# A change to a kernel

A Trainium2 kernel in Tile for eight cores. Each change is traced through the code before it is run; then its result is given, and at the end why.

## The inputs

From the reference program:

~~~python
D_MODEL = 2048
BATCH = 1
SEQ = 256
DEPTH = 2
N_MIXERS = 2
NORM_EPS = 1e-6
ATT_HEADS = 16
ATT_HEAD_DIM = D_MODEL // ATT_HEADS
ATT_WIDTH = ATT_HEADS * ATT_HEAD_DIM
MOBA_BLOCK = 256
MOBA_TOPK = 3
MOBA_QCHUNK = 16
ROPE_THETA = 10000.0
MLSTM_HEADS = 8
MLSTM_V_WIDTH = 2 * D_MODEL
MLSTM_V_DIM = MLSTM_V_WIDTH // MLSTM_HEADS
MLSTM_QK_DIM = MLSTM_V_DIM // 2
MLSTM_QK_WIDTH = MLSTM_HEADS * MLSTM_QK_DIM
MLSTM_CONV = 4
MLSTM_CHUNK = 64
MLSTM_IN_WIDTH = 2 * MLSTM_QK_WIDTH + 3 * MLSTM_V_WIDTH + 2 * MLSTM_HEADS
kernel_name = "hybrid_moba_mlstm_adaln"
_drawn_inputs = setup_float32
def setup_float32(seed: int = 0) -> dict:
    key = jax.random.key(0)
    ks = jax.random.split(key, 16)
    d = D_MODEL
    n_att = (DEPTH + 1) // 2
    n_ml = DEPTH // 2
    nrm = jax.random.normal
    x = nrm(ks[0], (BATCH, SEQ, d), jnp.float32)
    c = nrm(ks[1], (BATCH, d), jnp.float32)
    norm_w = 1.0 + 0.02 * nrm(ks[2], (DEPTH, d), jnp.float32)
    ada_w = nrm(ks[3], (DEPTH, d, 3 * d), jnp.float32) * d ** -0.5
    ada_b = 0.02 * nrm(ks[4], (DEPTH, 3 * d), jnp.float32)
    att_w_in = nrm(ks[5], (n_att, d, 4 * ATT_WIDTH), jnp.float32) * d ** -0.5
    att_q_norm = 1.0 + 0.02 * nrm(ks[6], (n_att, ATT_HEAD_DIM), jnp.float32)
    att_k_norm = 1.0 + 0.02 * nrm(ks[7], (n_att, ATT_HEAD_DIM), jnp.float32)
    att_w_out = nrm(ks[8], (n_att, ATT_WIDTH, d), jnp.float32) * ATT_WIDTH ** -0.5
    mlstm_w_in = nrm(ks[9], (n_ml, d, MLSTM_IN_WIDTH), jnp.float32) * d ** -0.5
    i_bias = 0.1 * nrm(ks[10], (n_ml, MLSTM_HEADS), jnp.float32)
    f_bias = 3.0 + 3.0 * jax.random.uniform(ks[11], (n_ml, MLSTM_HEADS), jnp.float32)
    mlstm_gate_b = jnp.concatenate([i_bias, f_bias], axis=-1)
    mlstm_conv_w = nrm(ks[12], (n_ml, MLSTM_CONV, 2 * MLSTM_QK_WIDTH), jnp.float32) * MLSTM_CONV ** -0.5
    mlstm_norm_w = 1.0 + 0.02 * nrm(ks[13], (n_ml, MLSTM_V_WIDTH), jnp.float32)
    mlstm_w_out = nrm(ks[14], (n_ml, MLSTM_V_WIDTH, d), jnp.float32) * MLSTM_V_WIDTH ** -0.5
    return {"x": x, "c": c, "norm_w": norm_w, "ada_w": ada_w, "ada_b": ada_b,
            "att_w_in": att_w_in, "att_q_norm": att_q_norm, "att_k_norm": att_k_norm,
            "att_w_out": att_w_out, "mlstm_w_in": mlstm_w_in, "mlstm_gate_b": mlstm_gate_b,
            "mlstm_conv_w": mlstm_conv_w, "mlstm_norm_w": mlstm_norm_w, "mlstm_w_out": mlstm_w_out}
def setup_float32(seed=0):
    import zlib
    import numpy as np
    out = dict(_drawn_inputs(seed))
    spreads = {}
    factors = {'norm_w': 6.063, 'att_q_norm': 8.0, 'att_k_norm': 8.0, 'mlstm_norm_w': 8.0}
    for name, (base, spread) in spreads.items():
        noise = np.random.default_rng([zlib.crc32(name.encode()), seed]).standard_normal(out[name].shape)
        drawn = base * np.exp(spread * noise) if base else spread * noise
        out[name] = __import__('jax').numpy.asarray(drawn.astype(out[name].dtype))
    for name, factor in factors.items():
        out[name] = (out[name] * factor).astype(out[name].dtype)
    return out
def setup_inputs():
    return {k: jnp.asarray(v).astype(jnp.bfloat16) for k, v in setup_float32(0).items()}
~~~

## The kernel

This version passes the check below.

~~~python
import numpy as np
import concourse.bass as bass
import concourse.masks as masks
from concourse import mybir
G8 = [list(range(8))]
BF, FP, F32 = mybir.dt.bfloat16, mybir.dt.float16, mybir.dt.float32
AF = mybir.ActivationFunctionType
OP = mybir.AluOpType
AX = mybir.AxisListType
EPS = 1e-6
SYNC = mybir.DependencyInfo(mybir.DependencyClass.Sync, mybir.DependencyReason.DATA)
def input_shard_spec():
    ax = ("core_a", "core_b", "hbm")
    return {"att_w_out": (None, None, ax), "mlstm_w_out": (None, None, ax)}
def _rope_tables():
    half = 64
    inv = 10000.0 ** (-np.arange(half, dtype=np.float32) / half)
    ang = np.arange(256, dtype=np.float32)[:, None] * inv[None, :].astype(np.float32)
    cos, sin = np.cos(ang), np.sin(ang)
    t = np.concatenate([cos, sin], -1).astype(np.float32)
    return np.ascontiguousarray(t.reshape(2, 128, 128).transpose(1, 0, 2))
def kernel(tc, ins, outs):
    nc = tc.nc
    V, S, T, P = nc.vector, nc.scalar, nc.tensor, nc.gpsimd
    pid = nc.sync.partition_id()
    out = outs[0]
    pools = []
    def pool(**k):
        p = (tc.psum_pool if k.pop("ps", False) else tc.sbuf_pool)(**k)
        pools.append(p)
        return p.__enter__()
    cp = pool(name="cp", bufs=1)
    wp = pool(name="wp", bufs=1)
    ap_ = pool(name="ap", bufs=1)
    tp = pool(name="tp", bufs=2)
    psA = pool(name="psA", bufs=4, ps=True)
    psB = pool(name="psB", bufs=4, ps=True)
    def acc():
        return psA.tile([128, 512], F32, name="acc", tag="acc")
    def pm(shape, dt=F32):
        return psB.tile(shape, dt, name="pm", tag="pm")
    identb = cp.tile([128, 128], BF, name="identb")
    masks.make_identity(nc, identb[:])
    identh = cp.tile([128, 128], FP, name="identh")
    masks.make_identity(nc, identh[:])
    ident = cp.tile([128, 128], F32, name="ident")
    masks.make_identity(nc, ident[:])
    maskb = cp.tile([128, 128], BF, name="maskb")
    masks.make_causal_mask(nc, maskb[:], -1e30)
    triU = cp.tile([128, 128], F32, name="triU")
    masks.make_upper_triangular(nc, triU[:], 1.0, True)
    ones = cp.tile([128, 128], F32, name="ones")
    V.memset(ones[:], 1.0)
    onesm = cp.tile([8, 128], F32, name="onesm")
    V.memset(onesm[:], 1.0 / 2048.0)
    onesb = cp.tile([128, 2], BF, name="onesb")
    V.memset(onesb[:], 1.0)
    onesr = cp.tile([1, 128], BF, name="onesr")
    V.memset(onesr[:], 1.0)
    zb = cp.tile([128, 512], BF, name="zb")
    V.memset(zb[:], 0.0)
    e10 = cp.tile([1, 2], BF, name="e10")
    V.memset(e10[:], 0.0)
    V.memset(e10[:, 0:1], 1.0)
    epst = cp.tile([128, 1], F32, name="epst")
    V.memset(epst[:], EPS)
    onet = cp.tile([128, 1], F32, name="onet")
    V.memset(onet[:], 1.0)
    S.preload_act_table_set("natural_log_exp_and_others")
    DEPTH = 4
    loads = []
    def load(o, i, depth=DEPTH):
        ld = nc.sync.dma_start(out=o, in_=i)
        if len(loads) >= depth:
            tc.add_manual_dep(ld.ins, loads[-depth].ins.name, SYNC, reason="pace")
        loads.append(ld)
    def small(o, i):
        nc.sync.dma_start(out=o, in_=i)
    xv = ins["x"][0].rearrange("(h p) c -> p h c", p=128)
    xt = ap_.tile([128, 2, 2048], BF, name="xt", tag="x8a")
    S.dma_start(out=xt[:, 0], in_=xv[:, 0])
    sm = cp.tile([48, 128], BF, name="sm")
    S.dma_start(out=sm[0:16], in_=ins["c"].rearrange("o (k p) -> (o k) p", p=128))
    S.dma_start(out=sm[16:48], in_=ins["norm_w"].rearrange("l (k p) -> (l k) p", p=128))
    adab = cp.tile([1, 2, 3, 256], BF, name="adab")
    qkr = cp.tile([1, 2, 128], BF, name="qkr")
    cw = cp.tile([8, 256], BF, name="cw")
    pidP = nc.gpsimd.partition_id()
    for g in range(2):
        P.dma_start(out=cw[4 * g : 4 * g + 4], in_=ins["mlstm_conv_w"][0][:, bass.ds(pidP * 256 + 2048 * g, 256)])
    P.dma_start(out=qkr[:, 0], in_=ins["att_q_norm"][:])
    P.dma_start(out=qkr[:, 1], in_=ins["att_k_norm"][:])
    ada = [ins["ada_w"][l].rearrange("(kt p) (g c) -> p kt g c", p=128, g=3) for l in range(2)]
    ass = [None, None]
    adg = [None, None]
    rope = tp.tile([128, 2, 128], F32, name="rope", bufs=1)
    early = [
        (rope[:], nc.inline_tensor(_rope_tables(), name="rope_tab")[:]),
        (adab[:], ins["ada_b"].rearrange("l (g c) -> l g c", g=3)[:, :, bass.ds(pid * 256, 256)].unsqueeze(0)),
    ]
    def load_ass(l):
        ass[l] = wp.tile([128, 16, 2, 256], BF, name="ass", tag="ass")
        for k in range(0, 16, 4):
            for g in range(2):
                load(ass[l][:, k : k + 4, g], ada[l][:, k : k + 4, g, bass.ds(pid * 256, 256)])
                if early and (k, g) > (0, 0):
                    small(*early.pop(0))
    def load_adg(l):
        adg[l] = wp.tile([128, 16, 256], BF, name="adg", tag="adg")
        for k in range(0, 16, 4):
            load(adg[l][:, k : k + 4], ada[l][:, k : k + 4, 2, bass.ds(pid * 256, 256)], 3)
    load_ass(0)
    load(xt[:, 1], xv[:, 1])
    w1a = wp.tile([128, 16, 2, 256], BF, name="w1a", tag="w1a")
    w1b = wp.tile([128, 16, 2, 256], BF, name="w1b", tag="w1b")
    w1v = ins["att_w_in"][0].rearrange("(kt p) (g c) -> p kt g c", p=128, g=4)
    nwr = cp.tile([1, 512], BF, name="nwr")
    gbr = cp.tile([128, 16], BF, name="gbr")
    oh = cp.tile([128, 8], F32, name="oh")
    xs = ap_.tile([128, 2, 256], BF, name="xs")
    smalls = [
        (oh[:], nc.inline_tensor(np.eye(8, dtype=np.float32).reshape(64), name="eye8")[bass.ds(pid * 8, 8)].partition_broadcast(128)),
        (gbr[:], ins["mlstm_gate_b"][0].partition_broadcast(128)),
        (nwr[:], ins["mlstm_norm_w"][:, bass.ds(pid * 512, 512)]),
    ]
    pieces = [(w1a, k, g, g) for k in range(0, 16, 4) for g in range(2)]
    pieces += [(w1b, k, g, 2 + g) for g in (1, 0) for k in range(0, 16, 4)]
    for n, (w, k, g, c) in enumerate(pieces):
        load(w[:, k : k + 4, g], w1v[:, k : k + 4, c, bass.ds(pid * 256, 256)], 3 if n < 4 else DEPTH)
        if smalls and n > 4:
            small(*smalls.pop(0))
    wo1 = wp.tile([128, 16, 256], BF, name="wo1")
    wo1v = ins["att_w_out"][0].rearrange("(kt p) c -> p kt c", p=128)
    for k in range(0, 16, 4):
        load(wo1[:, k : k + 4], wo1v[:, k : k + 4], 3)
    load_adg(0)
    small(xs[:], ins["x"][0].rearrange("(h p) c -> p h c", p=128)[:, :, bass.ds(pid * 256, 256)])
    load_ass(1)
    w2v = ins["mlstm_w_in"][0].rearrange("(kt p) c -> p kt c", p=128)
    wg = wp.tile([128, 16, 16], BF, name="wg")
    w2qk = wp.tile([128, 16, 512], BF, name="w2qk")
    w2v_ = wp.tile([128, 16, 512], BF, name="w2v")
    w2o = wp.tile([128, 16, 512], BF, name="w2o", tag="ass")
    w2z = wp.tile([128, 16, 512], BF, name="w2z", tag="w1a")
    def load_tok(n, w):
        for k in range(16):
            load(w[:, k : k + 1], w2v[:, k : k + 1, bass.ds(pid * 512 + 4096 * (n + 1), 512)], (1, 2, 3, 4)[k] if n == 0 and k < 4 else 6)
    load_tok(0, w2v_)
    load(wg[:], w2v[:, :, 16384:16400])
    for s in range(2):
        for k in range(0, 16, 2):
            load(w2qk[:, k : k + 2, s * 256 : s * 256 + 256], w2v[:, k : k + 2, bass.ds(pid * 256 + s * 2048, 256)], 6)
    load_tok(1, w2o)
    load_tok(2, w2z)
    load_adg(1)
    wo2 = wp.tile([128, 32, 256], BF, name="wo2", tag="w1b")
    wo2v = ins["mlstm_w_out"][0].rearrange("(kt p) c -> p kt c", p=128)
    for k in range(0, 32, 4):
        load(wo2[:, k : k + 4], wo2v[:, k : k + 4])
    def rsqrt(o, i, n, tmp):
        S.activation(tmp, i, AF.Ln, bias=epst[0 : i.shape[0]], scale=1.0 / n)
        return S.activation(o, tmp, AF.Exp, scale=-0.5)
    def gather(*groups):
        outs_ = [d for g in groups for d, _, _ in g]
        with tc.collective(replica_groups=G8, shared_outs=outs_, sems=len(groups)) as cc:
            ns = []
            for g, recv in zip(groups, cc.sems):
                n = 0
                for d, s, pat in g:
                    n += cc.remote_dma_broadcast_einops(d, s, remote_sem=recv, repeat=pat)
                ns.append(n)
            for g, recv, n in zip(groups, cc.sems, ns):
                cc.wait_inc(recv, n, acquire=[d for d, _, _ in g])
    cT = cp.tile([128, 48], F32, name="cT")
    ce = cp.tile([128, 16], F32, name="ce")
    ch = cp.tile([128, 16, 2], BF, name="ch")
    def c_prep():
        pt = pm([128, 48], BF)
        T.transpose(pt[:], sm[:], identb[0:48, 0:48])
        V.tensor_copy(cT[:], pt[:])
        S.activation(ce[:], cT[:, 0:16], AF.Exp, scale=-1.0)
        V.tensor_scalar_add(ce[:], ce[:], 1.0)
        V.reciprocal(ce[:], ce[:])
        V.tensor_mul(ce[:], ce[:], cT[:, 0:16])
        V.tensor_copy(ch[:, :, 0], ce[:])
        V.tensor_sub(ch[:, :, 1], ce[:], ch[:, :, 0])
    def ada_begin(nj, bias):
        ps = pm([128, nj, 2])
        T.matmul(ps[:], lhsT=zb[:, 0:128], rhs=zb[:, 0 : 2 * nj], start=True, stop=False, skip_group_check=True)
        for j in range(nj):
            T.matmul(ps[:, j], lhsT=bias(j), rhs=e10[:], start=False, stop=False, skip_group_check=True)
        return ps
    def ada_part(ps, w, nj, k0, k1):
        for kt in range(k0, k1):
            for j in range(nj):
                T.matmul(ps[:, j], lhsT=w(kt, j), rhs=ch[:, kt], start=False, stop=(kt == 15), skip_group_check=True)
    def ada_end(ps, nj):
        o = tp.tile([128, nj], F32, name="adac", tag="adac%d" % nj, bufs=2)
        V.tensor_reduce(o[:], ps[:], AX.X, OP.add)
        return o
    def ss_w(l):
        return lambda kt, j: ass[l][:, kt, j // 2, (j % 2) * 128 : (j % 2) * 128 + 128]
    def ss_begin(l):
        return ada_begin(4, lambda j: adab[:, l, j // 2, (j % 2) * 128 : (j % 2) * 128 + 128])
    def mod_end(l, ps):
        c = ada_end(ps, 4)
        allr = ap_.tile([128, 8, 4], F32, name="mall%d" % l)
        return allr, (allr[:], c[:], "R p f -> S p R f")
    def mod_cols(l, allr):
        a = cp.tile([128, 8, 2], F32, name="a%d" % l)
        V.scalar_tensor_tensor(
            a[:], allr[:, :, 2:4], 1.0, cT[:, 16 + 16 * l : 32 + 16 * l].rearrange("p (r j) -> p r j", j=2), OP.add, OP.mult
        )
        sh = cp.tile([128, 8, 2], F32, name="sh%d" % l)
        V.tensor_copy(sh[:], allr[:, :, 0:2])
        return a[:].rearrange("p r j -> p (r j)"), sh[:].rearrange("p r j -> p (r j)")
    def mod_gate(l):
        ps = ada_begin(2, lambda j: adab[:, l, 2, j * 128 : j * 128 + 128])
        ada_part(ps, lambda kt, j: adg[l][:, kt, j * 128 : j * 128 + 128], 2, 0, 16)
        return ada_end(ps, 2)
    xnT = ap_.tile([128, 16, 256], FP, name="xnT", tag="x8c")
    ssx = cp.tile([128, 2], F32, name="ssx")
    rsx = cp.tile([128, 2], F32, name="rsx")
    rtx = cp.tile([128, 2], F32, name="rtx")
    xns = [None, None]
    def xprep_sq(h):
        xn = ap_.tile([128, 2048], FP, name="xn%d" % h, tag="xn", bufs=2)
        S.activation(xn[:], xt[:, h], AF.Square, accum_out=ssx[:, h : h + 1])
        rsqrt(rsx[:, h : h + 1], ssx[:, h : h + 1], 2048, rtx[:, h : h + 1])
    def xprep_n(h):
        xns[h] = ap_.tile([128, 2048], FP, name="xnn%d" % h, tag="xn", bufs=2)
        V.tensor_scalar_mul(xns[h][:], xt[:, h], rsx[:, h : h + 1])
    def xtr(h, b):
        p = pm([128, 8, 128], FP)
        for k in range(8):
            T.transpose(p[:, k], xns[h][:, (b * 8 + k) * 128 : (b * 8 + k) * 128 + 128], identh[:])
        if h == 0 and b == 0:
            V.tensor_copy(xnT[:, 0:8, 0:128], p[:])
        elif h == 1:
            V.tensor_copy(xnT[:, b * 8 : b * 8 + 4, 128:256], p[:, 0:4])
            S.copy(xnT[:, b * 8 + 4 : b * 8 + 8, 128:256], p[:, 4:8])
        else:
            for c in range(0, 8, 4):
                S.copy(xnT[:, b * 8 + c : b * 8 + c + 4, h * 128 : h * 128 + 128], p[:, c : c + 4])
    hT = ap_.tile([128, 16, 256], FP, name="hT", tag="x8d")
    def h_norm(h, kts, e):
        c = slice(h * 128, h * 128 + 128)
        for kt in kts:
            if e == "A":
                S.activation(hT[:, kt, c], xnT[:, kt, c], AF.Identity, bias=sh0[:, kt : kt + 1], scale=a0[:, kt : kt + 1])
            else:
                (V if e == "V" else P).tensor_scalar(hT[:, kt, c], xnT[:, kt, c], a0[:, kt : kt + 1], sh0[:, kt : kt + 1], OP.mult, OP.add)
    qkw = cp.tile([128, 2, 128], F32, name="qkw")
    rC = [cp.tile([128, 2, 128], F32, name="rC%d" % h) for h in range(2)]
    rS = [cp.tile([128, 2, 128], F32, name="rS%d" % h) for h in range(2)]
    def rope_prep():
        p = pm([128, 256])
        T.matmul(p[:], lhsT=onesr[:], rhs=qkr[:].rearrange("o a d -> o (a d)"), start=True, stop=True)
        S.copy(qkw[:].rearrange("p a d -> p (a d)"), p[:])
    def rope_tab(h):
        co = rope[:, h, 0:64].unsqueeze(1).to_broadcast([128, 2, 64])
        si = rope[:, h, 64:128].unsqueeze(1).to_broadcast([128, 2, 64])
        for a in range(2):
            P.tensor_tensor(rC[h][:, a].rearrange("p (u d) -> p u d", u=2), co, qkw[:, a].rearrange("p (u d) -> p u d", u=2), OP.mult)
        P.tensor_tensor(rS[h][:, :, 0:64], si, qkw[:, :, 64:128], OP.mult)
        P.tensor_tensor(rS[h][:, :, 64:128], si, qkw[:, :, 0:64], OP.mult)
    xT = ap_.tile([128, 2, 256], BF, name="xT")
    def x_tr():
        p = pm([128, 2, 256], BF)
        for j in range(2):
            for h in range(2):
                T.transpose(p[:, j, h * 128 : h * 128 + 128], xs[:, h, j * 128 : j * 128 + 128], identb[:])
        V.tensor_copy(xT[:], p[:])
    def proj1(p, w, h, k0, k1):
        for kt in range(k0, k1):
            T.matmul(p, lhsT=hT[:, kt, h * 128 : h * 128 + 128], rhs=w(kt), start=kt == 0, stop=kt == 15)
    qkT, vS, szs, Prs, rss, PTs, pos = [[None, None] for _ in range(7)]
    SCL = 128.0**-0.5
    OT = [ap_.tile([128, 8, 2, 128], FP, name="OT%d" % h, tag="OT%d" % h) for h in range(2)]
    srqs = [None, None]
    def a_qk(h, pqk):
        qs = tp.tile([128, 4, 128], F32, name="qs", tag="b2", bufs=5)
        S.copy(qs[:].rearrange("p i d -> p (i d)"), pqk[:])
        ssq = tp.tile([128, 4], F32, name="ssq")
        rq = tp.tile([128, 4], F32, name="rq")
        rt = tp.tile([128, 4], F32, name="rt")
        junk = tp.tile([128, 128], BF, name="junk")
        for i in range(4):
            S.activation(junk[:], qs[:, i], AF.Square, accum_out=ssq[:, i : i + 1])
        rsqrt(rq[:], ssq[:], 128, rt[:])
        return qs, rq
    def a_qku(h, qs, rq):
        u1 = tp.tile([128, 4, 128], F32, name="u1", tag="b2", bufs=5)
        u2 = tp.tile([128, 4, 128], F32, name="u2", tag="b2", bufs=5)
        def v5(x):
            return x.rearrange("p (a i) d -> p a i d", a=2)
        def b5(x):
            return x.unsqueeze(2).to_broadcast([128, 2, 2, x.shape[-1]])
        V.tensor_tensor(v5(u1[:]), v5(qs[:]), b5(rC[h][:]), OP.mult)
        V.tensor_tensor(v5(u2[:, :, 0:64]), v5(qs[:, :, 64:128]), b5(rS[h][:, :, 0:64]), OP.mult)
        V.tensor_tensor(v5(u2[:, :, 64:128]), v5(qs[:, :, 0:64]), b5(rS[h][:, :, 64:128]), OP.mult)
        V.tensor_tensor(u1[:, 2:4, 0:64], u1[:, 2:4, 0:64], u2[:, 2:4, 0:64], OP.subtract)
        V.tensor_tensor(u1[:, 2:4, 64:128], u1[:, 2:4, 64:128], u2[:, 2:4, 64:128], OP.add)
        qu = tp.tile([128, 2, 128], FP, name="qu", bufs=1)
        V.tensor_tensor(qu[:, :, 0:64], u1[:, 0:2, 0:64], u2[:, 0:2, 0:64], OP.subtract)
        V.tensor_tensor(qu[:, :, 64:128], u1[:, 0:2, 64:128], u2[:, 0:2, 64:128], OP.add)
        srq = tp.tile([128, 2], F32, name="srq")
        kn = tp.tile([128, 2, 128], FP, name="kn", bufs=1)
        for i in range(2):
            S.activation(kn[:, i], u1[:, 2 + i], AF.Copy, scale=rq[:, 2 + i : 3 + i])
        V.tensor_scalar_mul(srq[:], rq[:, 0:2], SCL)
        srqs[h] = srq
        return qu, kn
    def a_tq(h, qn):
        pT = pm([128, 4, 128], FP)
        for i in range(4):
            T.transpose(pT[:, i], qn[i // 2][:, i % 2], identh[:])
        qkT[h] = ap_.tile([128, 4, 128], FP, name="qkT%d" % h)
        V.tensor_copy(qkT[h][:], pT[:])
    def a_s(h):
        nk = (h + 1) * 128
        pS = pm([128, 2, nk])
        for i in range(2):
            for kb in range(h + 1):
                r = pS[:, i, kb * 128 : kb * 128 + 128]
                if kb == h:
                    T.matmul(r, lhsT=identb[:], rhs=maskb[:], start=True, stop=False, skip_group_check=True)
                T.matmul(r, lhsT=qkT[h][:, i], rhs=qkT[kb][:, 2 + i], start=kb != h, stop=True, skip_group_check=True)
        nm = tp.tile([128, 2], F32, name="nm")
        V.tensor_reduce(nm[:], pS[:], AX.X, OP.max, negate=True)
        V.tensor_tensor(nm[:], nm[:], srqs[h][:], OP.mult)
        Pr = tp.tile([128, 2, 256], FP, name="Pr", bufs=1)
        rs = tp.tile([128, 2], F32, name="rs")
        for i in range(2):
            S.activation(Pr[:, i, 0:nk], pS[:, i], AF.Exp, bias=nm[:, i : i + 1], scale=srqs[h][:, i : i + 1], accum_out=rs[:, i : i + 1])
        Prs[h], rss[h] = Pr, rs
    def a_pt(h):
        pP = pm([128, 2, h + 1, 128], FP)
        for i in range(2):
            for kb in range(h + 1):
                T.transpose(pP[:, i, kb], Prs[h][:, i, kb * 128 : kb * 128 + 128], identh[:])
        PT = tp.tile([128, 2, 2, 128], FP, name="PT", bufs=1)
        V.tensor_copy(PT[:, :, 0 : h + 1], pP[:])
        PTs[h] = PT
        V.reciprocal(rss[h][:], rss[h][:])
    def a_z(h, pz):
        sz = tp.tile([128, 256], F32, name="sz", tag="s1", bufs=4)
        zr = tp.tile([128, 256], F32, name="zr", tag="s1", bufs=4)
        S.activation(sz[:], pz[:, 0:256], AF.Exp, scale=-1.0)
        V.tensor_scalar(sz[:], sz[:], 1.0, 1e19, OP.add, OP.min)
        szs[h] = (zr, sz, pz)
    def a_zl(h):
        zr, sz, pz = szs[h]
        S.activation(sz[:], sz[:], AF.Ln)
        S.activation(sz[:], sz[:], AF.Exp, scale=-1.0)
    def a_z2(h):
        zr, sz, pz = szs[h]
        V.tensor_tensor(zr[:], sz[:], pz[:, 0:256], OP.mult)
        szs[h] = zr
    def a_v(h, pv):
        vS[h] = ap_.tile([128, 2, 128], FP, name="vS%d" % h)
        S.copy(vS[h][:], pv[:, 0:256].rearrange("p (i d) -> p i d", i=2))
    def a_pv(h):
        po = pm([128, 2, 128])
        for i in range(2):
            for kb in range(h + 1):
                T.matmul(po[:, i], lhsT=PTs[h][:, i, kb], rhs=vS[kb][:, i], start=kb == 0, stop=kb == h)
        og = tp.tile([128, 2, 128], FP, name="og", bufs=1)
        for i in range(2):
            V.scalar_tensor_tensor(og[:, i], po[:, i], rss[h][:, i : i + 1], szs[h][:, i * 128 : i * 128 + 128], OP.mult, OP.mult)
        return og
    def a_og(h, og):
        pO = pm([128, 2, 128], FP)
        for i in range(2):
            T.transpose(pO[:, i], og[:, i], identh[:])
        ogT = tp.tile([128, 2, 128], FP, name="ogT")
        S.copy(ogT[:], pO[:])
        return [(OT[h][:], ogT[:], "R p j f -> S p R j f")]
    x1 = [ap_.tile([128, 2, 128], FP, name="x1_%d" % h) for h in range(2)]
    X1 = [ap_.tile([128, 8, 2, 128], FP, name="X1_%d" % h, tag="xn", bufs=2) for h in range(2)]
    SSR = [ap_.tile([8, 128], F32, name="SSR%d" % h) for h in range(2)]
    pys = [None, None]
    def out1_mm(h, js=(0, 1)):
        if 0 in js:
            pys[h] = pm([128, 2, 128])
        py = pys[h]
        for j in js:
            for kt in range(16):
                T.matmul(py[:, j], lhsT=wo1[:, kt, j * 128 : j * 128 + 128], rhs=OT[h][:, kt // 2, kt % 2], start=kt == 0, stop=kt == 15)
    def out1_fin(h, g0):
        py = pys[h]
        for j in range(2):
            V.scalar_tensor_tensor(x1[h][:, j], py[:, j], g0[:, j : j + 1], xT[:, j, h * 128 : h * 128 + 128], OP.mult, OP.add)
        sq = tp.tile([128, 2, 128], BF, name="sq", bufs=1)
        V.tensor_tensor(sq[:], x1[h][:], x1[h][:], OP.mult)
        pr = pm([1, 128])
        for j in range(2):
            T.matmul(pr[:], lhsT=onesb[:, 0:1], rhs=sq[:, j], start=j == 0, stop=j == 1)
        row = tp.tile([1, 128], F32, name="ssrow", bufs=1)
        V.tensor_copy(row[:], pr[:])
        return [(X1[h][:], x1[h][:], "R p j f -> S p R j f"), (SSR[h][:], row[:], "R p f -> S (R p) f")]
    h1t = ap_.tile([128, 16, 256], FP, name="h1T", tag="x8d")
    h1T = [h1t[:, :, h * 128 : h * 128 + 128] for h in range(2)]
    rBs = [None, None]
    def norm2_r(h):
        pms = pm([128, 128])
        T.matmul(pms[:], lhsT=onesm[:], rhs=SSR[h][:], start=True, stop=True)
        rt = tp.tile([128, 128], F32, name="rBt", bufs=1)
        S.activation(rt[:], pms[:], AF.Ln, bias=epst[:])
        rB = tp.tile([128, 1, 128], FP, name="rB")
        S.activation(rB[:, 0], rt[:], AF.Exp, scale=-0.5)
        rBs[h] = rB
    n2ts = [None, None]
    def norm2_t(h):
        X = X1[h][:].rearrange("p r j f -> p (r j) f")
        n2ts[h] = []
        for c in range(4):
            if c % 2 == 0:
                tt = tp.tile([128, 8, 128], FP, name="n2t", tag="b2", bufs=5)
            t = tt[:, (c % 2) * 4 : (c % 2) * 4 + 4]
            V.tensor_tensor(t, X[:, c * 4 : c * 4 + 4], rBs[h][:].to_broadcast([128, 4, 128]), OP.mult)
            n2ts[h].append(t)
    def norm2(h, a1, sh1, c0=0, c1=4):
        for c in range(c0, c1):
            t = n2ts[h][c]
            for k in range(4):
                kt = c * 4 + k
                if kt % 8 in (3, 5, 7):
                    S.activation(h1T[h][:, kt], t[:, k], AF.Identity, bias=sh1[:, kt : kt + 1], scale=a1[:, kt : kt + 1])
                else:
                    V.tensor_scalar(h1T[h][:, kt], t[:, k], a1[:, kt : kt + 1], sh1[:, kt : kt + 1], OP.mult, OP.add)
    qkraw = ap_.tile([128, 4, 260], FP, name="qkraw")
    V.memset(qkraw[:, :, 0:4], 0.0)
    mq = [ap_.tile([128, 4, 128], FP, name="mq%d" % h) for h in range(2)]
    v2 = [ap_.tile([128, 512], FP, name="v2_%d" % h) for h in range(2)]
    wgs = cp.tile([128, 16, 2], BF, name="wgs")
    gb = cp.tile([128, 2], F32, name="gb")
    cwT = cp.tile([128, 2, 8], F32, name="cwT")
    nwb = cp.tile([128, 512], F32, name="nwb")
    def prep2_w():
        t = tp.tile([128, 16, 2, 8], F32, name="wgt", tag="s1", bufs=4)
        V.tensor_tensor(t[:], wg[:].rearrange("p k (g r) -> p k g r", g=2), oh[:].unsqueeze(1).unsqueeze(1).to_broadcast([128, 16, 2, 8]), OP.mult)
        with nc.allow_low_precision("one-hot selection, exact"):
            V.tensor_reduce(wgs[:], t[:], AX.X, OP.add)
    def prep2():
        p = pm([128, 2, 8], BF)
        for j in range(2):
            T.transpose(p[:, j], cw[:, j * 128 : j * 128 + 128], identb[0:8, 0:8])
        V.tensor_copy(cwT[:], p[:])
    def prep2_n():
        t2 = tp.tile([128, 2, 8], F32, name="gbt", bufs=1)
        V.tensor_tensor(t2[:], gbr[:].rearrange("p (g r) -> p g r", g=2), oh[:].unsqueeze(1).to_broadcast([128, 2, 8]), OP.mult)
        V.tensor_reduce(gb[:], t2[:], AX.X, OP.add)
    def prep2_nw():
        p = pm([128, 512])
        T.matmul(p[:], lhsT=onesr[:], rhs=nwr[:], start=True, stop=True)
        S.activation(nwb[:], p[:], AF.Copy, scale=0.25)
    pq2, pv2, pg2, po2, pz2 = [None] * 2, [None] * 2, [None] * 2, [None] * 2, [None] * 2
    def proj_qk(h, t0, t1):
        if t0 == 0:
            pq2[h] = acc()
        for t in range(t0, t1):
            for kt in range(16):
                T.matmul(pq2[h][:, t * 128 : t * 128 + 128], lhsT=w2qk[:, kt, t * 128 : t * 128 + 128], rhs=h1T[h][:, kt], start=kt == 0, stop=kt == 15)
        if t1 == 4:
            S.copy(qkraw[:, :, 4 + h * 128 : 132 + h * 128], pq2[h][:].rearrange("p (t f) -> p t f", t=4))
    def mm_tok(p, h, w, k0, k1, c0=0, c1=512):
        for kt in range(k0, k1):
            T.matmul(p[:, 0 : c1 - c0], lhsT=h1T[h][:, kt], rhs=w[:, kt, c0:c1], start=kt == 0, stop=kt == 15)
    def v_fin(h, p):
        S.copy(v2[h][:], p[:])
    lfs, Bs, negM, dA = [None] * 2, [None] * 2, [None] * 2, [None] * 2
    gs, nfs, Ds = [None] * 2, [None] * 2, [None] * 2
    pgs = [None] * 2
    def gates_mm(h):
        pgs[h] = pm([128, 2])
        for kt in range(16):
            T.matmul(pgs[h][:], lhsT=h1T[h][:, kt], rhs=wgs[:, kt], start=kt == 0, stop=kt == 15)
    def gates_a(h):
        pg = pgs[h]
        g = tp.tile([128, 2], F32, name="g")
        V.tensor_tensor(g[:], pg[:], gb[:], OP.add)
        nf = tp.tile([128, 1], F32, name="nf")
        V.scalar_tensor_tensor(nf[:], g[:, 1:2], -1.0, g[:, 1:2], OP.mult, OP.min)
        S.activation(nf[:], nf[:], AF.Exp)
        S.activation(nf[:], nf[:], AF.Ln, bias=onet[:])
        lf = cp.tile([128, 1], F32, name="lf%d" % h)
        lfs[h] = lf
        gs[h] = g
        V.scalar_tensor_tensor(lf[:], g[:, 1:2], 0.0, nf[:], OP.min, OP.subtract)
    def gates_b(h):
        g = gs[h]
        pb = pm([128, 1])
        T.matmul(pb[:], lhsT=triU[:], rhs=lfs[h][:], start=True, stop=h == 0)
        if h == 1:
            T.matmul(pb[:], lhsT=ones[:], rhs=lfs[0][:], start=False, stop=True)
        B = cp.tile([128, 1], F32, name="B%d" % h)
        Bs[h] = B
        V.tensor_copy(B[:], pb[:])
        a = tp.tile([128, 1], F32, name="a")
        V.tensor_tensor(a[:], g[:, 0:1], B[:], OP.subtract)
        dA[h] = cp.tile([128, 128], F32, name="dA%d" % h)
        V.tensor_scalar_mul(dA[h][:], ident[:], a[:])
    def gates_c(h):
        pa = pm([128, (h + 1) * 128])
        for kb in range(h + 1):
            r = pa[:, kb * 128 : kb * 128 + 128]
            T.matmul(r, lhsT=ones[:], rhs=dA[kb][:], start=True, stop=kb != h, skip_group_check=True)
            if kb == h:
                T.matmul(r, lhsT=identb[:], rhs=maskb[:], start=False, stop=True, skip_group_check=True)
        nM = cp.tile([128, 1], F32, name="nM%d" % h)
        negM[h] = nM
        V.tensor_reduce(nM[:], pa[:], AX.X, OP.max, negate=True)
        V.tensor_scalar_min(nM[:], nM[:], 0.0)
        D = tp.tile([128, 256], F32, name="D")
        S.activation(D[:, 0 : (h + 1) * 128], pa[:], AF.Exp, bias=nM[:])
        Ds[h] = D
    dgw = wp.tile([128, 2, 2, 4, 128], FP, name="dgw")
    def conv_prep(j0):
        for j in range(j0, j0 + 1):
            for g in range(2):
                for k in range(4):
                    V.tensor_scalar_mul(dgw[:, g, j, k], identh[:], cwT[:, j, g * 4 + k : g * 4 + k + 1])
    def conv(h):
        p = pm([128, 4, 128])
        for t in range(4):
            for k in range(4):
                T.matmul(p[:, t], lhsT=dgw[:, t // 2, t % 2, k], rhs=qkraw[:, t, 1 + k + h * 128 : 129 + k + h * 128], start=k == 0, stop=k == 3)
        e = tp.tile([128, 4, 128], F32, name="cve", tag="b2", bufs=5)
        S.activation(e[:], p[:], AF.Exp, scale=-1.0)
        V.tensor_scalar(e[:], e[:], 1.0, 1e19, OP.add, OP.min)
        S.activation(e[:], e[:], AF.Ln)
        S.activation(e[:], e[:], AF.Exp, scale=-1.0)
        V.tensor_tensor(mq[h][:], p[:], e[:], OP.mult)
    pre1, pre2, STs, dens, SDs = [[None] * 2 for _ in range(5)]
    last_exp = [None]
    def m_s(h):
        D = Ds[h]
        nk = (h + 1) * 128
        ps = pm([128, nk])
        for kb in range(h + 1):
            for t in range(2):
                T.matmul(ps[:, kb * 128 : kb * 128 + 128], lhsT=mq[h][:, t], rhs=mq[kb][:, 2 + t], start=t == 0, stop=t == 1, skip_group_check=True)
        SD = tp.tile([128, 256], BF, name="SD", bufs=1)
        den = tp.tile([128, 1], F32, name="den")
        V.scalar_tensor_tensor(SD[:, 0:nk], ps[:], 1.0 / 16.0, D[:, 0:nk], OP.mult, OP.mult, accum_out=den[:])
        SDs[h], dens[h] = SD, den
        ebm = tp.tile([128, 1], F32, name="ebm")
        V.tensor_tensor(ebm[:], negM[h][:], Bs[h][:], OP.subtract)
        S.activation(ebm[:], ebm[:], AF.Exp)
        V.scalar_tensor_tensor(den[:], den[:], -1.0, den[:], OP.mult, OP.max)
        V.tensor_tensor(den[:], den[:], ebm[:], OP.max)
        V.reciprocal(den[:], den[:])
    def m_t(h):
        pT = pm([128, h + 1, 128], BF)
        for kb in range(h + 1):
            T.transpose(pT[:, kb], SDs[h][:, kb * 128 : kb * 128 + 128], identb[:])
        ST = tp.tile([128, 2, 128], BF, name="ST", bufs=1)
        V.tensor_copy(ST[:, 0 : h + 1], pT[:])
        STs[h] = ST
    def m_n(h):
        pn = pm([128, 512])
        for kb in range(h + 1):
            T.matmul(pn[:], lhsT=STs[h][:, kb], rhs=v2[kb][:], start=kb == 0, stop=kb == h)
        inv = dens[h]
        ssn = tp.tile([128, 1], F32, name="ssn")
        junk = tp.tile([128, 512], BF, name="junkn", tag="s1", bufs=4)
        S.activation(junk[:], pn[:], AF.Square, scale=inv[:], accum_out=ssn[:])
        r = tp.tile([128, 1], F32, name="rr")
        rt = tp.tile([128, 1], F32, name="rrt")
        last_exp[0] = rsqrt(r[:], ssn[:], 512, rt[:])
        V.tensor_tensor(r[:], r[:], inv[:], OP.mult)
        pre1[h] = tp.tile([128, 512], F32, name="pre1", tag="b2", bufs=5)
        V.scalar_tensor_tensor(pre1[h][:], pn[:], r[:], nwb[:], OP.mult, OP.mult)
    OT2 = [ap_.tile([128, 2, 8, 2, 128], FP, name="OT2_%d" % h, tag="x8" + "ac"[h]) for h in range(2)]
    def o_gate(h, p):
        th = tp.tile([128, 512], F32, name="tho", tag="b2", bufs=5)
        t = S.activation(th[:], p[:], AF.Tanh, scale=0.5)
        tc.add_manual_dep(t.ins, last_exp[0].ins.name, SYNC, reason="table order")
        pre2[h] = tp.tile([128, 512], F32, name="pre2", tag="b2", bufs=5)
        V.scalar_tensor_tensor(pre2[h][:], th[:], 1.0, pre1[h][:], OP.add, OP.mult)
    def z_gate(h, c, p):
        cs = slice(c * 256, c * 256 + 256)
        th = tp.tile([128, 256], F32, name="thz", tag="s1", bufs=4)
        S.activation(th[:], p[:, 0:256], AF.Tanh, scale=0.5)
        tz = tp.tile([128, 256], F32, name="tz", tag="s1", bufs=4)
        V.tensor_tensor(tz[:], p[:, 0:256], pre2[h][:, cs], OP.mult)
        og = tp.tile([128, 256], FP, name="og2")
        V.scalar_tensor_tensor(og[:], th[:], 1.0, tz[:], OP.add, OP.mult)
        return og
    ogT2s = [None, None]
    def z_tr(h, c, og):
        if c == 0:
            ogT2s[h] = tp.tile([128, 4, 128], FP, name="ogT2")
        pT = pm([128, 2, 128], FP)
        for t in range(2):
            T.transpose(pT[:, t], og[:, t * 128 : t * 128 + 128], identh[:])
        S.copy(ogT2s[h][:, c * 2 : c * 2 + 2], pT[:])
    def z_gather(h):
        gather([(OT2[h][:, c], ogT2s[h][:, c * 2 : c * 2 + 2], "R p j f -> S p R j f") for c in range(2)])
    x1tok = [ap_.tile([128, 256], FP, name="x1tok%d" % h) for h in range(2)]
    def x1_tok(h):
        p = pm([128, 256], FP)
        for j in range(2):
            T.transpose(p[:, j * 128 : j * 128 + 128], x1[h][:, j], identh[:])
        S.copy(x1tok[h][:], p[:])
    G1B = cp.tile([128, 256], F32, name="G1B")
    g1s = [None]
    def gate1_mm():
        g1s[0] = mod_gate(1)
    def gate1_b():
        g1 = g1s[0]
        p = pm([128, 256])
        ds = [tp.tile([128, 128], F32, name="dg") for _ in range(2)]
        for j in range(2):
            V.tensor_scalar_mul(ds[j][:], ident[:], g1[:, j : j + 1])
        for j in range(2):
            T.matmul(p[:, j * 128 : j * 128 + 128], lhsT=ones[:], rhs=ds[j][:], start=True, stop=True)
        V.tensor_copy(G1B[:], p[:])
    kts2 = [(c, r, j) for c in range(2) for r in range(8) for j in range(2)]
    def out2_mm(h, p, k0, k1, c0, c1):
        for n in range(k0, k1):
            c, r, j = kts2[n]
            T.matmul(p, lhsT=OT2[h][:, c, r, j], rhs=wo2[:, r * 4 + c * 2 + j, c0:c1], start=n == 0, stop=n == 31)
    Fs = [None, None]
    def out2_fin(h, p, c0, c1):
        n = c1 - c0
        f = tp.tile([128, 256], F32, name="f", tag="s1", bufs=4)
        V.tensor_tensor(f[:, 0:n], p, G1B[:, c0:c1], OP.mult)
        fb = tp.tile([128, 256], BF, name="fb", bufs=2)
        V.tensor_tensor(fb[:, 0:n], f[:, 0:n], x1tok[h][:, c0:c1], OP.add)
        if c0 == 0:
            Fs[h] = ap_.tile([128, 256 // n, 8, n], BF, name="F%d" % h, tag="OT%d" % h)
        F = Fs[h][:, c0 // n]
        gather([(F, fb[:, 0:n], "R p f -> S p R f")])
        nc.sync.dma_start(out=out[0, h * 128 : h * 128 + 128, :].rearrange("p (r f) -> p r f", r=8)[:, :, c0:c1], in_=F)
    def wqk(kt):
        return w1a[:, kt]
    def wz(kt):
        return w1b[:, kt, 1]
    def wv(kt):
        return w1b[:, kt, 0]
    def region(*e):
        o = tc.manual_schedule(engines={getattr(mybir.EngineType, x) for x in e})
        o.__enter__()
        return o
    def warm(n):
        p = pm([128, 512])
        for _ in range(n):
            T.matmul(p[:], lhsT=zb[:, 0:128], rhs=zb[:], start=True, stop=True, skip_group_check=True)
    order = region("PE", "DVE", "Activation", "Pool")
    c_prep()
    xprep_sq(0)
    ps0 = ss_begin(0)
    ada_part(ps0, ss_w(0), 4, 0, 4)
    rope_prep()
    rope_tab(0)
    xprep_n(0)
    xtr(0, 0)
    xtr(0, 1)
    ada_part(ps0, ss_w(0), 4, 4, 12)
    ada_part(ps0, ss_w(0), 4, 12, 16)
    mall, g = mod_end(0, ps0)
    prep2()
    gather([g])
    conv_prep(0)
    warm(7)
    a0, sh0 = mod_cols(0, mall)
    xprep_sq(1)
    h_norm(0, range(0, 8), "V")
    rope_tab(1)
    xprep_n(1)
    h_norm(0, range(8, 16, 2), "V")
    h_norm(0, range(9, 16, 2), "A")
    pqA = acc()
    proj1(pqA[:], wqk, 0, 0, 4)
    proj1(pqA[:], wqk, 0, 4, 8)
    xtr(1, 0)
    xtr(1, 1)
    proj1(pqA[:], wqk, 0, 8, 16)
    h_norm(1, range(0, 8), "V")
    h_norm(1, range(8, 16), "P")
    pqB = acc()
    proj1(pqB[:], wqk, 1, 0, 2)
    prep2_n()
    uA = a_qku(0, *a_qk(0, pqA))
    pzA = acc()
    proj1(pzA[:, 0:256], wz, 0, 0, 4)
    proj1(pqB[:], wqk, 1, 2, 4)
    proj1(pzA[:, 0:256], wz, 0, 4, 8)
    proj1(pqB[:], wqk, 1, 4, 5)
    proj1(pzA[:, 0:256], wz, 0, 8, 12)
    a_tq(0, uA)
    prep2_nw()
    proj1(pzA[:, 0:256], wz, 0, 12, 16)
    a_z(0, pzA)
    proj1(pqB[:], wqk, 1, 5, 6)
    a_s(0)
    pvA = acc()
    proj1(pvA[:, 0:256], wv, 0, 0, 4)
    a_zl(0)
    a_z2(0)
    proj1(pqB[:], wqk, 1, 6, 7)
    proj1(pvA[:, 0:256], wv, 0, 4, 8)
    proj1(pqB[:], wqk, 1, 7, 8)
    a_pt(0)
    proj1(pvA[:, 0:256], wv, 0, 8, 16)
    a_v(0, pvA)
    proj1(pqB[:], wqk, 1, 8, 10)
    ogA = a_pv(0)
    conv_prep(1)
    proj1(pqB[:], wqk, 1, 10, 13)
    gather(a_og(0, ogA))
    proj1(pqB[:], wqk, 1, 13, 16)
    uB = a_qku(1, *a_qk(1, pqB))
    pzB = acc()
    proj1(pzB[:, 0:256], wz, 1, 0, 16)
    a_z(1, pzB)
    g0 = mod_gate(0)
    a_tq(1, uB)
    a_zl(1)
    x_tr()
    out1_mm(0, (0,))
    a_s(1)
    a_z2(1)
    out1_mm(0, (1,))
    gx = out1_fin(0, g0)
    pvB = acc()
    proj1(pvB[:, 0:256], wv, 1, 0, 10)
    a_pt(1)
    proj1(pvB[:, 0:256], wv, 1, 10, 16)
    a_v(1, pvB)
    ps1 = ss_begin(1)
    ada_part(ps1, ss_w(1), 4, 0, 8)
    ogB = a_pv(1)
    ada_part(ps1, ss_w(1), 4, 8, 16)
    mall, g = mod_end(1, ps1)
    gB = a_og(1, ogB)
    gather(gx, [g], gB)
    norm2_r(0)
    norm2_t(0)
    warm(5)
    a1, sh1 = mod_cols(1, mall)
    norm2(0, a1, sh1, 0, 2)
    pv = acc()
    mm_tok(pv, 0, w2v_, 0, 4)
    out1_mm(1)
    norm2(0, a1, sh1, 2, 3)
    mm_tok(pv, 0, w2v_, 4, 8)
    gx = out1_fin(1, g0)
    gather(gx)
    norm2(0, a1, sh1, 3, 4)
    mm_tok(pv, 0, w2v_, 8, 16)
    v_fin(0, pv)
    prep2_w()
    order.__exit__(None, None, None)
    order = region("PE")
    gates_mm(0)
    gates_a(0)
    norm2_r(1)
    norm2_t(1)
    norm2(1, a1, sh1)
    proj_qk(0, 0, 2)
    pv = acc()
    mm_tok(pv, 1, w2v_, 0, 16)
    v_fin(1, pv)
    gates_b(0)
    proj_qk(1, 0, 2)
    gates_c(0)
    gates_mm(1)
    gates_a(1)
    proj_qk(0, 2, 4)
    gates_b(1)
    proj_qk(1, 2, 3)
    conv(0)
    proj_qk(1, 3, 4)
    gates_c(1)
    poA = acc()
    mm_tok(poA, 0, w2o, 0, 2)
    conv(1)
    mm_tok(poA, 0, w2o, 2, 8)
    m_s(0)
    x1_tok(0)
    mm_tok(poA, 0, w2o, 8, 12)
    m_t(0)
    m_s(1)
    mm_tok(poA, 0, w2o, 12, 16)
    m_n(0)
    poB = acc()
    mm_tok(poB, 1, w2o, 0, 3)
    m_t(1)
    x1_tok(1)
    mm_tok(poB, 1, w2o, 3, 7)
    m_n(1)
    mm_tok(poB, 1, w2o, 7, 16)
    o_gate(0, poA)
    o_gate(1, poB)
    pz = acc()
    mm_tok(pz, 0, w2z, 0, 16, 0, 256)
    z0 = z_gate(0, 0, pz)
    pz = acc()
    mm_tok(pz, 0, w2z, 0, 16, 256, 512)
    z1 = z_gate(0, 1, pz)
    gate1_mm()
    z_tr(0, 0, z0)
    pz = acc()
    mm_tok(pz, 1, w2z, 0, 8, 0, 256)
    z_tr(0, 1, z1)
    z_gather(0)
    mm_tok(pz, 1, w2z, 8, 16, 0, 256)
    gate1_b()
    z0 = z_gate(1, 0, pz)
    pz = acc()
    mm_tok(pz, 1, w2z, 0, 12, 256, 512)
    z_tr(1, 0, z0)
    mm_tok(pz, 1, w2z, 12, 16, 256, 512)
    z1 = z_gate(1, 1, pz)
    pA = acc()
    out2_mm(0, pA[:, 0:256], 0, 8, 0, 256)
    z_tr(1, 1, z1)
    z_gather(1)
    out2_mm(0, pA[:, 0:256], 8, 32, 0, 256)
    out2_fin(0, pA[:, 0:256], 0, 256)
    pB = acc()
    out2_mm(1, pB[:, 0:256], 0, 32, 0, 256)
    out2_fin(1, pB[:, 0:256], 0, 256)
    order.__exit__(None, None, None)
    for p_ in reversed(pools):
        p_.__exit__(None, None, None)
~~~

## The check

Each version is built for the chip and then run in the instruction-level simulator with its race detector on. The run must end, and the outputs must be finite and agree with the reference within bounds. A version can fail by a data race, a semaphore race, a deadlock, NaN or inf, wrong values, a read of memory that it has not written, or a refusal by the build. The simulator fills memory that was never written with NaN and refuses most reads of bytes that still belong to an earlier tile. Tile gives a tile its slot at its first write; tiles of one tag take their slots in the order in which the code first writes them, while other ready work may be reordered; a deadlock over slots is found when the kernel is built. The race detector takes semaphore waits and drains, with what follows from them, as order. Queue order serves between TensorE's matmuls and transposes, except in the row-tile case below; on another engine it does not order a compute instruction's write after an earlier compute instruction's read, whatever the distance. It also counts as data races, when nothing orders them, two engines on one PSUM bank and 32-partition quadrant, reads included; two matmuls from different row tiles of one tiling mode into one bank and quadrant; and two Pool instructions in which different Q7 cores both read or both write the same 16 partitions, the cores being counted from each operand's start partition. A wait on an engine's compute instruction covers its earlier compute instructions. Most reads of SBUF or PSUM bytes last written under another tensor's name are refused, padding included.

## Change 1, to the kernel above

~~~diff
--- before.py
+++ after.py
@@ -102,7 +102,7 @@
         ass[l] = wp.tile([128, 16, 2, 256], BF, name="ass", tag="ass")
         for k in range(0, 16, 4):
             for g in range(2):
-                load(ass[l][:, k : k + 4, g], ada[l][:, k : k + 4, g, bass.ds(pid * 256, 256)])
+                load(ass[l][:, k : k + 4, g], ada[l][:, k : k + 4, g, bass.ds(pid * 256, 256)], 4 + l)
                 if early and (k, g) > (0, 0):
                     small(*early.pop(0))
     def load_adg(l):
@@ -735,11 +735,11 @@
     ogB = a_pv(1)
     ada_part(ps1, ss_w(1), 4, 8, 16)
     mall, g = mod_end(1, ps1)
+    norm2_r(0)
+    norm2_t(0)
     gB = a_og(1, ogB)
     gather(gx, [g], gB)
-    norm2_r(0)
-    norm2_t(0)
-    warm(5)
+    warm(4)
     a1, sh1 = mod_cols(1, mall)
     norm2(0, a1, sh1, 0, 2)
     pv = acc()
@@ -755,44 +755,44 @@
     prep2_w()
     order.__exit__(None, None, None)
     order = region("PE")
-    gates_mm(0)
-    gates_a(0)
     norm2_r(1)
+    proj_qk(0, 0, 2)
     norm2_t(1)
     norm2(1, a1, sh1)
-    proj_qk(0, 0, 2)
     pv = acc()
     mm_tok(pv, 1, w2v_, 0, 16)
     v_fin(1, pv)
-    gates_b(0)
-    proj_qk(1, 0, 2)
-    gates_c(0)
+    gates_mm(0)
+    gates_a(0)
+    proj_qk(0, 2, 4)
     gates_mm(1)
     gates_a(1)
-    proj_qk(0, 2, 4)
+    proj_qk(1, 0, 2)
+    gates_b(0)
+    conv(0)
     gates_b(1)
-    proj_qk(1, 2, 3)
-    conv(0)
-    proj_qk(1, 3, 4)
+    proj_qk(1, 2, 4)
+    gates_c(0)
     gates_c(1)
     poA = acc()
-    mm_tok(poA, 0, w2o, 0, 2)
+    mm_tok(poA, 0, w2o, 0, 4)
     conv(1)
-    mm_tok(poA, 0, w2o, 2, 8)
+    mm_tok(poA, 0, w2o, 4, 8)
     m_s(0)
     x1_tok(0)
-    mm_tok(poA, 0, w2o, 8, 12)
+    mm_tok(poA, 0, w2o, 8, 14)
     m_t(0)
+    mm_tok(poA, 0, w2o, 14, 16)
+    poB = acc()
+    mm_tok(poB, 1, w2o, 0, 2)
     m_s(1)
-    mm_tok(poA, 0, w2o, 12, 16)
     m_n(0)
-    poB = acc()
-    mm_tok(poB, 1, w2o, 0, 3)
+    mm_tok(poB, 1, w2o, 2, 8)
     m_t(1)
     x1_tok(1)
-    mm_tok(poB, 1, w2o, 3, 7)
+    mm_tok(poB, 1, w2o, 8, 11)
     m_n(1)
-    mm_tok(poB, 1, w2o, 7, 16)
+    mm_tok(poB, 1, w2o, 11, 16)
     o_gate(0, poA)
     o_gate(1, poB)
     pz = acc()
~~~

### Trace

1. The diff, hunk by hunk.
- `load_ass`: the pacing depth becomes `4 + l`, so 4 for layer 0 and 5 for layer 1. It touches the manual dependencies among the `ass` loads.
- First region: `norm2_r(0)` and `norm2_t(0)` move above `gB = a_og(1, ogB)` and `gather(gx, [g], gB)`. `warm(5)` becomes `warm(4)`. Touched: `SSR[0]`, `X1[0]` (tag `xn`, bufs 2), `rB`, `n2t` (tag `b2`, bufs 5), one `pm` bank.
- Second region: the gates, `proj_qk`, `conv`, `m_*` and `mm_tok` calls are reordered, and several `mm_tok` ranges are split elsewhere. Touched: `acc` and `pm` banks, and tags `g`, `nf`, `a`, `D`, `SD`, `ST`, `b2`.

2. Depth. `if len(loads) >= depth` adds an edge from the new load to `loads[-depth]`. For l = 1 each load waits for the fifth load back instead of the fourth. Is any data order carried by these edges? The edges carry the reason "pace". The slot reuse of tag `ass` is ordered by the tile's own release, and `ada_part` waits on the written bytes. Closed.

3. Moved `norm2_r(0)`. It issues `T.matmul(pms[:], lhsT=onesm[:], rhs=SSR[h][:], ...)`. Who writes `SSR[0]` before it? The tile is declared by `SSR = [ap_.tile([8, 128], F32, name="SSR%d" % h) for h in range(2)]`, which writes nothing.
- `gx = out1_fin(0, g0)` runs earlier, but its last line is `return [(X1[h][:], x1[h][:], ...), (SSR[h][:], row[:], ...)]`. That is a list of descriptors. It writes `x1[0]`, `sq`, `pr` and `row`, and neither `X1[0]` nor `SSR[0]`.
- The write into `SSR[0]` is `cc.remote_dma_broadcast_einops(d, s, ...)` inside `gather`. The gathers traced before the moved call are `gather([g])` for layer 0, with destination `mall0`, and `gather(a_og(0, ogA))`, with destination `OT[0]`. Neither names `SSR[0]`.
- The one call that takes this `gx` is `gather(gx, [g], gB)`, and it now comes after `norm2_r(0)`.

4. Could Tile delay the read until the gather? Dependencies come from the access history in trace order, so a read traced first depends on earlier writes only. The later collective write then becomes a write after that read. In addition, `order = region("PE", "DVE", "Activation", "Pool")` is a manual schedule over those engines, so the matmul keeps its place in the PE order. No edge makes it follow `cc.wait_inc(recv, n, acquire=[...])`. All 8 partitions x 128 floats of `SSR[0]` are read with no writer at all.

5. Moved `norm2_t(0)`. It reads `X = X1[h][:].rearrange(...)` in four VectorE multiplies (c = 0, 1, 2, 3), covering r·j = 0..15. `X1[0]` is again written only by the later gather. Its tag `xn` has two slots, which earlier belonged to `xn0`, `xnn0`, `xn1` and `xnn1`. Since a slot is given at the first write, `X1[0]` has no slot of its own at the read. Any bytes there would be those of an earlier tile such as `xnn0` or `xnn1`. This is the same fault a second time.

6. Might the read give NaN or wrong numbers instead of a refusal? `SSR0` has its own default tag and was never written, so a simulator that got that far would meet unwritten, NaN-filled memory at the matmul operand. The cause would be the same unwritten read. How the builder itself words a read of a tile that has no slot is not in the printed lines.

7. `norm2_r(1)` and `norm2_t(1)` in the second region: `gather(gx)` after `out1_fin(1, g0)` comes earlier, so `SSR[1]` and `X1[1]` have their writer first. Closed.

8. Gates. The new order is `gates_mm(0)`, `gates_a(0)`, `proj_qk(0, 2, 4)`, `gates_mm(1)`, `gates_a(1)`, then `gates_b(0)`, `gates_b(1)`, `gates_c(0)`, `gates_c(1)`.
- Tag `g` has two buffers from pool `tp`; `gs[0]` and `gs[1]` are both alive until `gates_b`, which makes two.
- `lfs[0]` is written before `gates_b(1)` reads it, and `dA[0]` and `dA[1]` are both written before `gates_c(1)`.
- `D` has two buffers for `Ds[0]` and `Ds[1]`. The slots suffice.

9. Convolution. `conv(0)` reads `qkraw[:, t, 1 + k : 129 + k]`, for k = 0..3 columns 1 to 131. Columns 0..3 come from the memset and 4..131 from the copy at `t1 == 4` in `proj_qk(0, 2, 4)`, which now precedes it. `conv(1)` reads 129..259 after `proj_qk(1, 2, 4)`. All written first.

10. `m_*`. `SD` has one buffer: `m_s(0)` writes, `m_t(0)` reads, then `m_s(1)` writes. `ST` has one buffer: `m_t(0)`, `m_n(0)`, then `m_t(1)`. `mm_tok` for `poA` covers 0–4, 4–8, 8–14, 14–16, and for `poB` 0–2, 2–8, 8–11, 11–16; each runs kt 0 to 15 once, with start at 0 and stop at 15. The four `acc` banks hold at most `pq2[0]`, `pv`, `pq2[1]` and `poA`, and earlier ones are released by their copies before `poB`. No fault here.

11. Ranking. Steps 3 to 5 hold on every schedule: `norm2_r(0)` consumes `SSR[0]`, and `norm2_t(0)` consumes `X1[0]`, before the only collective that writes them. The forecast is a refused read of memory that was never written, or that is still an earlier tile's under tag `xn`. NaN or a build-time stop over the unplaced tile are less likely labels for the same cause.

Verdict before the run: it reads memory that it has not written, or goes out of bounds (chance of passing: 3 in 100).

### Result

The version read memory that it had not written, or went out of bounds.

~~~text
concourse.bass_interp.WorkerFailure: Worker process crashed during simulation: 1 (exit code 1), 2 (exit code 1), 3 (exit code 1), 4 (exit code 1), 5 (exit code 1), 6 (exit code 1), 7 (exit code 1), 8 (exit code 1)
Worker 1 raised RuntimeError: Attempt to read data for sbuf tensor SSR0_333 (id: 62) accessed memory that's uninitialized
(The other workers' errors are in this exception's `raised`, and on stderr.)
~~~

## Trying a fix

Step 3 found it. `SSR0_333` (id 62) is the `SSR[0]` read by the hoisted `norm2_r(0)`, on all eight workers. Step 5's `X1[0]` has the same slip. Both reads need `gather(gx, [g], gB)` traced first; the later half 1 already has its gather.

~~~diff
--- before.py
+++ after.py
@@ -736,8 +736,8 @@
     ada_part(ps1, ss_w(1), 4, 8, 16)
     mall, g = mod_end(1, ps1)
+    gB = a_og(1, ogB)
+    gather(gx, [g], gB)
     norm2_r(0)
     norm2_t(0)
-    gB = a_og(1, ogB)
-    gather(gx, [g], gB)
     warm(4)
     a1, sh1 = mod_cols(1, mall)
~~~

With the gather first, both reads wait for counts announced with `acquire=` on `SSR[0]` and `X1[0]`. `warm(4)`, the pacing depth and the reordered second region stay. The hidden risk is that region: `SD` and `ST` keep one live tile each, `D` and `g` two, and every `mm_tok` range still covers 0 to 16 once. No slot cycle or early read is visible there, so a pass is likely. Chance of passing: 96 in 100.

The patched version passed the check.

The pass confirms the ordering fault and its cure. `gather(gx, [g], gB)` again precedes both reads, and the depth, `warm(4)` and the second region stay. The patched version was not run on a chip. The hoist above `a_og(1, ogB)` is given up; a separate `gather(gx)` before it could keep it (not run). "on all eight workers" overstates the message: eight workers crashed, but the printed text gives only Worker 1's error. The `X1[0]` half was not tested alone.

## Why change 1 failed

The rule that decides the case is settled from the tool's source: `cc.wait_inc` executes nothing by default, and this core's later reads and writes of buffers in `acquire=` wait for the count. A read traced earlier is not held. Before the change, the whole gather, its acquires included, stood ahead of `norm2_r(0)`.

The result on hardware would suffer too: with no wait, the matmul would take whatever bytes lay in SBUF, so the norm factor would be wrong (not run).

The trace in hindsight. The forecast was right, and steps 3 and 4 decided it. The result settles the doubt left open in step 6: the build went through, and the simulator refused the uninitialised read. The second fault, from step 5, was not reached by the message; how it would have been reported is not known. The patched version does not have it, because `X1[0]` is among the buffers acquired before `norm2_t(0)`. Its pass also bears out steps 7 to 10 on the reordered second region.

To carry over. When a consumer is moved ahead of a gather, find the line that issues the push into each buffer it reads and the wait that acquires that buffer; a helper that returns descriptors has sent nothing.
